# A change to a kernel

A Trainium2 kernel in raw Bass. Each change is traced through the code before it is run; then its result is given, and at the end why.

## The inputs

From the reference program:

~~~python
D_MODEL = 1024
BATCH = 1
SEQ = 256
DEPTH = 1
GRID_W = 64
CTX_LEN = 256
N_MIXERS = 2
A_HEADS = 4
A_DK = 128
A_DV = 256
N_DIR = 2
CHUNK = 64
D_FF = 2816
EPS = 1e-6
A_PROJ = 2 * A_HEADS * A_DK + A_HEADS * A_DV + D_MODEL + 2 * N_DIR * A_HEADS
N_A = sum(1 for i in range(DEPTH) if i % N_MIXERS == 0)
N_B = DEPTH - N_A
DEPTH_2 = 2
N_A_LAYERS = DEPTH_2 // 2
N_B_LAYERS = DEPTH_2 - N_A_LAYERS
N_SUBLAYERS = 3
GLA_HEADS = 4
GLA_DK = D_MODEL // 2 // GLA_HEADS
GLA_DV = D_MODEL // GLA_HEADS
GLA_GATE_RANK = 16
GLA_TAU = 16.0
GLA_CHUNK = 64
MLA_HEADS = 8
QK_NOPE = 128
QK_ROPE = 64
V_HEAD = 128
KV_LORA = 256
Q_LORA = 384
ROPE_THETA = 10000.0
Q_BLOCK = 128
MAX_POS_OFFSET = 1024
_drawn_inputs = setup_inputs
def setup_inputs(seed=0):
    out = dict(first_inputs(seed))
    for name, value in second_inputs(seed + 1).items():
        if name != "x":
            out[name + "_2"] = value
    return out
def setup_inputs(seed=0):
    import zlib
    import numpy as np
    out = dict(_drawn_inputs(seed))
    spreads = {}
    factors = {'g_ffn': 3.145,
     'a_head_gain': 5.197,
     'f_b_conv': 8.0,
     'kv_cond_b_2': 8.0,
     'mla_g_q_2': 3.983}
    for name, (base, spread) in spreads.items():
        noise = np.random.default_rng([zlib.crc32(name.encode()), seed]).standard_normal(out[name].shape)
        drawn = base * np.exp(spread * noise) if base else spread * noise
        out[name] = __import__('jax').numpy.asarray(drawn.astype(out[name].dtype))
    for name, factor in factors.items():
        out[name] = (out[name] * factor).astype(out[name].dtype)
    return out
~~~

## The kernel

This version passes the check below. Parts that the changes do not touch are left out, as marked.

~~~python
import concourse.bass as bass
from concourse import mybir
from contextlib import ExitStack
import numpy as np
D, SEQ, FF = 1024, 256, 2816
P = 128
DT = D // P
FT = FF // P
HEADS, DK, DV, CHUNK = 4, 128, 256, 64
MLA_HEADS, ROPE, Q_LORA = 8, 64, 384
EPS = 1e-6
TILES = 16
CW = TILES * P
# ... lines 14 to 19 left out
N_CHUNKS = C_FFN[-1] + FFN_CHUNKS
EARLY = [C_FFN[1], C_GLA, C_FFN[2], C_FFN[3], C_FFN[4], C_KV + 1]
NORMAL = [c for c in range(N_CHUNKS) if c not in EARLY and c - 1 not in EARLY]
STREAM = list(range(N_CHUNKS))
# ... lines 24 to 28 left out
FIRST_MODS = 16
N_UNITS = N_MOD - FIRST_MODS
COND_UNITS = M_COND[0] - FIRST_MODS
RAW_SLOTS, HI_SLOTS = 5, 4
# ... lines 33 to 56 left out
def build(nc, w_stream, m_stream, w_gup, xT, ctxT, c_cols, c_row, c2_row, cols_d, const_d,
          pos_d, out_d):
    f32, f32r, i32 = mybir.dt.float32, mybir.dt.float32r, mybir.dt.int32
    ALU, ACT, AX = mybir.AluOpType, mybir.ActivationFunctionType, mybir.AxisListType
    LN_EXP = "natural_log_exp_and_others"
    ctx = ExitStack()
    with ctx:
# ... lines 64 to 66 left out
        def sem(name):
            if name not in sems:
                sems[name] = ctx.enter_context(nc.semaphore(name))
            return sems[name]
        raw = sb("raw", [P, RAW_SLOTS, CW])
# ... lines 72 to 75 left out
        X = sb("X", [P, 2, D])
        hh = sb("hh", [P, DT, 2, SEQ], f32r)
        hhi, hlo = hh[:, :, 0], hh[:, :, 1]
# ... lines 79 to 108 left out
        mrow = at("mrow", 4, [4, FIRST_MODS * P])
        hid_hi = at("hid_hi", 8, [P, FT, SEQ], f32r)
        hid_lo = at("hid_lo", 8 + FT, [P, FT, SEQ], f32r)
        XF = at("XF", 36, [P, DT, SEQ])
# ... lines 113 to 155 left out
        SQF = at("SQF", 52, [P, DT, SEQ])
# ... lines 157 to 167 left out
        banks = ctx.enter_context(nc.psum_tensor("bank", [P, 8, 512], f32))
        bank = [banks[:, b] for b in range(8)]
# ... lines 170 to 176 left out
        ident, ones = cst("ident"), cst("ones")
        cb2, crow = cst("sel"), cst("madd")
        s_raw = [sem(f"raw_loaded{j}") for j in range(RAW_SLOTS)]
        s_hi, s_lo, s_pe = sem("chunk_rounded"), sem("chunk_rest"), sem("chunk_used")
# ... lines 181 to 184 left out
        def w_hi(c, a, b):
            if c in EARLY or c - 1 in EARLY:
                return whx[:, int(c not in EARLY), a:b]
            return whi[:, hi_slot(c), a:b]
        def hi_free(c):
            if c in EARLY or c - 1 in EARLY:
                n = EARLY.index(c if c in EARLY else c - 1)
                return ((s_pe, C_FFN[0] + FT + 8), (s_pe, C_FFN[1] + FT + 8), (s_st, 3 * HEADS),
                        (s_pe, C_FFN[2] + FT + 8), (s_pv, MLA_HEADS), (s_pe, C_FFN[3] + FT + 8))[n]
            n = NORMAL.index(c) - HI_SLOTS
            return (s_pe, NORMAL[n] + 1) if n >= 0 else None
        def w_lo(c, a, b):
            return wlo[:, c % RAW_SLOTS, a:b]
        units, units_ahead = [0], {}
        THIRD = COND_UNITS + 2
        def unit_slot(u):
            return u % 2 if u < THIRD else (2, 0, 1)[(u - THIRD) % 3]
        def unit_ahead(u):
            return next((v for v in range(u - 1, -1, -1) if unit_slot(v) == unit_slot(u)),
                        COND_UNITS - 1 if u == THIRD else None)
        def unit_loads(u):
# ... lines 206 to 211 stand in the diff
            act.wait_ge(s_raw[c % RAW_SLOTS], 16 * (c // RAW_SLOTS + 1))
            if hi_free(c):
                act.wait_ge(*hi_free(c))
            nc.scalar.activation(w_hi(c, 0, CW), raw[:, c % RAW_SLOTS], ACT.Copy).then_inc(s_hi, 1)
        def act_half_split(act, c, half):
            if half == 0:
                act.wait_ge(s_raw[c % RAW_SLOTS], 16 * (c // RAW_SLOTS + 1))
                if hi_free(c):
                    act.wait_ge(*hi_free(c))
            a, b = half * D, half * D + D
            ins = nc.scalar.activation(w_hi(c, a, b), raw[:, c % RAW_SLOTS, a:b], ACT.Copy)
            if half:
                ins.then_inc(s_hi, 1)
        def dve_split(dve, c):
            if c >= N_CHUNKS:
                return
            units_ahead[c] = units[0]
            dve.wait_ge(s_hi, c + 1)
            nc.vector.tensor_tensor(w_lo(c, 0, CW), raw[:, c % RAW_SLOTS], w_hi(c, 0, CW).bitcast(f32),
                                    ALU.subtract).then_inc(s_lo, 1)
        def mm(out, lhsT, rhs, start):
            return nc.tensor.matmul(out, lhsT, rhs, start=start, stop=True, skip_group_check=True)
        def mm3(out, c, s, rhi, rlo, start):
            wh, wl = w_hi(c, s * P, (s + 1) * P), w_lo(c, s * P, (s + 1) * P)
            mm(out, wh, rhi, start)
            mm(out, wh, rlo, False)
            return mm(out, wl, rhi, False)
        def mm3w(out, c, w, hi, lo, start):
            wh, wl = w_hi(c, w, w + 512), w_lo(c, w, w + 512)
            mm(out, hi, wh, start)
            mm(out, hi, wl, False)
            return mm(out, lo, wh, False)
        def mm3p(out, c, k, hi, lo, start):
            out = out.rearrange("p (c m n) -> p c m n", c=2, m=2)
            wh, wl = [w.rearrange("p c (m k n) -> p c m k n", m=2, k=DT)[:, :, :, k]
                      for w in (whx if c in EARLY else whi[:, hi_slot(c):hi_slot(c) + 2], wlo[:, c % RAW_SLOTS:c % RAW_SLOTS + 2])]
            mm(out, hi, wh, start)
            mm(out, hi, wl, False)
            return mm(out, lo, wh, False)
        def mm2(out, c, s, both, start):
            mm(out, w_hi(c, s * P, (s + 1) * P), both.rearrange("p a n -> p (a n)"), start)
            return mm(out[:, 0:SEQ], w_lo(c, s * P, (s + 1) * P), both[:, 0], False)
        s_h = sem("input_tile_split")
        s_hhi = sem("input_tile_rounded")
        def pe_pair(pe, c, bk, hi=hhi, lo=hlo, last=True, wait=None, between=None):
            pe.wait_ge(s_lo, c + 1)
            for m in range(2):
                if m and between:
                    between()
                for k in range(DT):
                    if m == 0 and wait is not None:
                        pe.wait_ge(s_h, wait + k + 1)
# ... lines 264 to 278 stand in the diff
                for g in range(4):
                    k = k0 + g
                    ins = mm3w(o, c, g * 512, his[n](k), los[n](k), k == 0)
            ins.then_inc(s_pe, 1)
        s_yb = sem("out_group_ready")
        GROUPS = [(t, h) for t in range(2) for h in range(2)]
        def out_bank(t, h):
            return bank[2 * t + h][:]
# ... lines 287 to 291 left out
        def pe_out_chunk(pe, c, k0, hi, lo, first, fourth=None):
            for g in range(2):
                for t, h in GROUPS:
                    if fourth is not None and (t, h, g) == (1, 1, 0):
                        pe.wait_ge(*fourth)
                    ins = mm3w(out_bank(t, h), c, g * D + h * 512, tok(hi, k0 + g, t), tok(lo, k0 + g, t),
# ... lines 298 to 302 left out
        def pe_out_last(pe, c0, k0, hi, lo, order=TAIL, first=lambda: None, second=lambda: None, mid=None):
            for i, n in order:
                t, h = GROUPS[i]
# ... lines 306 to 318 left out
        def pe_out_long(pe, c0, k0, hi, lo, ready=lambda n: None, pre=lambda half: None):
            for i, n in LONG_TAIL:
                t, h = GROUPS[i]
                if (i, n) == (0, n):
                    pe.wait_ge(s_lo, c0 + n + 1)
# ... lines 324 to 326 left out
                for g in range(2):
                    k = k0 + 2 * n + g
                    ins = mm3w(out_bank(t, h), c0 + n, g * D + h * 512, tok(hi, k, t), tok(lo, k, t), False)
# ... lines 330 to 334 left out
        s_sq, s_stat, s_rstd, s_ln = sem("squares"), sem("mean_square"), sem("rstd"), sem("log_mean_square")
        NORMS = [8, 8] + [2] * 4 + [2] + [3]
        N_X1, N_CTX, N_GHEAD, N_KVL, N_QL = 0, 1, 2, 6, 7
        def sq(n):
            return SQF if n < N_KVL else SQL
        def act_squares(act, n, src, wait=None, table=True):
            if table:
                act.preload_act_table_set(LN_EXP)
            for j in range(NORMS[n]):
                if wait is not None:
                    act.wait_ge(*wait(j))
# ... lines 346 to 351 stand in the diff
                pe.wait_ge(s_ln, n)
            for j in range(NORMS[n]):
                pe.wait_ge(s_sq, before + j + 1)
                ins = mm(bank[7][:, (n % 2) * SEQ:(n % 2 + 1) * SEQ], ones, sq(n)[:, j], j == 0)
            ins.then_inc(s_stat, 1)
        def act_rstd(act, n, dim):
            act.wait_ge(s_stat, n + 1)
            if n:
                act.wait_ge(s_rstd, n)
            nc.scalar.activation(lnt[:], bank[7][:, (n % 2) * SEQ:(n % 2 + 1) * SEQ], ACT.Ln, bias=eps[:, 0:1],
                                 scale=1.0 / dim).then_inc(s_ln, 1)
            act.wait_ge(s_ln, n + 1)
# ... lines 364 to 368 left out
        def link(dve, ins):
            vsteps[0] += 1
            ins.then_inc(s_vstep, 1)
            dve.wait_ge(s_vstep, vsteps[0])
# ... lines 373 to 380 left out
        for _name in ("x1", "ctx", "f0", "f1", "gla", "f2", "f3", "kv", "mla", "f4"):
            MODULATED[_name] = _n
            _n += 8 if _name in ("x1", "ctx") else 4 if _name == "kv" else 11
        def dve_modulate(dve, n, A, sh, stage, src, hi=hhi, lo=hlo):
            u0 = U[stage]
            dve.wait_ge(s_rstd, n + 1)
            for j in range(DT + 1):
                if j < DT:
                    if u0 or j >= 3:
                        dve.wait_ge(s_h, u0 + max(j - 2, 0))
                    nc.vector.scalar_tensor_tensor(out=T[:, j % 3], in0=src[:, j], scalar=A(j), in1=rs(n),
                                                   op0=ALU.mult, op1=ALU.mult).then_inc(s_t, 1)
                if j:
                    k = j - 1
                    dve.wait_ge(s_hhi, u0 + k + 1)
# ... lines 396 to 406 stand in the diff
            _n += 4 if _name == "kv" else 8 if _name in ("x1", "ctx", "lstm_y", "gla_y", "mla_y") else 12
        PIECES = ((0, 2), (2, 4), (4, 6), (6, 8))
        def first_ready(name, k):
            return U[name] + k // 2 + 1
        def second_ready(name, k):
            return U[name] + len(PIECES) + k + 1
# ... lines 413 to 435 left out
        def xrow(t, h):
            return X[:, t, h * 512:(h + 1) * 512]
# ... lines 438 to 444 left out
        def pe_pre(pe, pre, t, halves=(0, 1)):
            for half in halves:
                pe.wait_ge(s_xn, 4 * PRES.index(pre) + 2 * t + half + 1)
                for j in range(4 * half, 4 * half + 4):
# ... lines 449 to 452 left out
                    nc.tensor.transpose(turned(t, j), XN[:, j * P:(j + 1) * P], ident).then_inc(s_tpn, 1)
        def pe_turn_out(pe, t):
            for j in range(DT):
                if j % 4 == 0:
                    pe.wait_ge(s_xu, XU["f4"] + 2 * t + j // 4 + 1)
                nc.tensor.transpose(bank[(6, 4)[t] + j // 4][:, (j % 4) * P:(j % 4 + 1) * P],
                                    X[:, t, j * P:(j + 1) * P], ident).then_inc(s_tpn, 1)
# ... lines 460 to 462 left out
        def dve_half(dve, n):
            dve.wait_ge(s_xsq, OTHERS.index(n) + 1)
            nc.vector.tensor_scalar(uu[:, n:n + 1], ss[:, n, 0:1], 1.0 / D, EPS, ALU.mult, ALU.add).then_inc(s_uu, 1)
# ... lines 466 to 468 left out
        def act_row_rstd(act, n, src, wait, out=False, between=None):
# ... lines 470 to 489 left out
        def act_turned_out(act, t):
            act.wait_ge(s_tpn, turned_from(None) + 8 * t + 8)
            nc.scalar.activation(OUT[:, 4:8, t * P:(t + 1) * P], four(bank[(7, 5)[t]][:]), ACT.Copy).then_inc(s_fo, 1)
# ... lines 493 to 551 left out
        def act_scaled(act, name, t, tiles):
            m0, _, q = PRE[name]
            p0 = turned_from("f3" if name == "kv" else name)
            act.wait_ge(s_h, U[name] + (2 if name == "kv" else len(PIECES)) * t)
# ... lines 556 to 561 left out
        def dve_scaled(dve, name, tiles):
            m0, _, q = PRE[name]
            dve.wait_ge(s_tpn, turned_from(name) + bank_turned(0, tiles[-1]))
# ... lines 565 to 568 left out
        def dve_first_piece(dve, name, i):
# ... lines 570 to 575 left out
            nc.vector.tensor_copy(part(hhi), TX[:, a:b]).then_inc(s_hhi, 1)
            dve.wait_ge(s_hhi, U[name] + i + 1)
            nc.vector.tensor_tensor(part(hlo), TX[:, a:b], part(hhi).bitcast(f32), ALU.subtract).then_inc(s_h, 1)
# ... lines 579 to 588 left out
        def dve_kv_piece(dve, t, b):
            t0, u0 = MODULATED["kv"] + 2 * t, U["kv"] + 2 * t
# ... lines 591 to 593 left out
            dve.wait_ge(s_hhi, u0 + b + 1)
            nc.vector.tensor_tensor(part(klo), TX[:, 4 * b:4 * b + 4], part(khi).bitcast(f32),
                                    ALU.subtract).then_inc(s_h, 1)
        def dve_second_tiles(dve, name):
            t0, u0 = MODULATED[name] + 3, U[name] + len(PIECES)
            for j in range(DT + 1):
                if j < DT:
                    dve.wait_ge(s_t, t0 + j + 1)
                    nc.vector.tensor_copy(tok(hhi, j, 1), TX[:, j]).then_inc(s_hhi, 1)
                if j:
                    k = j - 1
                    dve.wait_ge(s_hhi, u0 + k + 1)
                    nc.vector.tensor_tensor(tok(hlo, k, 1), TX[:, k], tok(hhi, k, 1).bitcast(f32),
                                            ALU.subtract).then_inc(s_h, 1)
# ... lines 608 to 621 left out
        def dve_update(dve, stage, t, behind=lambda h: None):
# ... lines 623 to 625 left out
            for h in range(2):
                dve.wait_ge(s_tw, twc[0] - 1 + h)
                if stage in PLAIN:
                    nc.vector.tensor_tensor(xrow(t, h), xrow(t, h), TW[:, h], ALU.add).then_inc(s_xu, 1)
# ... lines 630 to 633 left out
                else:
                    n = rn("post", stage, t)
                    dve.wait_ge(s_rr, n + 1)
                    nc.vector.scalar_tensor_tensor(out=xrow(t, h), in0=TW[:, h], scalar=rr[:, n:n + 1],
                                                   in1=xrow(t, h), op0=ALU.mult, op1=ALU.add).then_inc(s_xu, 1)
                behind(h)
            if stage == "f0":
# ... lines 641 to 646 left out
                nc.vector.scalar_tensor_tensor(out=uu[:, nf:nf + 1], in0=ss[:, nf, 1:2], scalar=1.0 / D,
                                               in1=uu[:, nf:nf + 1], op0=ALU.mult, op1=ALU.add).then_inc(s_uu, 1)
                dve.wait_ge(s_uu, OTHERS.index(nf) + 1)
                nc.vector.scalar_tensor_tensor(out=uu[:, np_:np_ + 1], in0=uu[:, nf:nf + 1], scalar=EPS,
                                               in1=uu[:, np_:np_ + 1], op0=ALU.mult, op1=ALU.add).then_inc(s_uu, 1)
# ... lines 652 to 695 left out
        def act_gate_row(act, stage, banks):
# ... lines 697 to 700 left out
            for h in range(2):
                nc.scalar.activation(crow[:, h * 512:(h + 1) * 512], bank[banks[h]][:], ACT.Copy).then_inc(s_crow, 1)
# ... lines 703 to 714 left out
        def dve_mod_bias(dve, a, b):
            dve.wait_ge(s_mused, b - FIRST_MODS)
# ... lines 717 to 721 left out
        def dve_gate_coef(dve, stage):
            if stage in PLAIN:
                a = 16 if stage == "lstm" else 40
                dve.wait_ge(s_mused, a + 8 - FIRST_MODS)
                nc.vector.tensor_tensor(mod[:, a:a + 8], mod[:, a:a + 8], cols[:, a:a + 8], ALU.add).then_inc(s_cgo, 1)
# ... lines 727 to 744 left out
        def mcol(a):
            return lambda j: mod[:, a + j:a + j + 1]
# ... lines 747 to 756 left out
        def pe_down_pair(pe, c):
            for t in range(2):
                for d in range(2):
                    if t == 0:
                        pe.wait_ge(s_lo, c + d + 1)
# ... lines 762 to 770 left out
        def pe_ffn(pe, f):
            c0, name = C_FFN[f], f"f{f}"
            pe.wait_ge(s_lo, c0 + 2)
            for t in range(2):
                for k in range(DT):
                    pe.wait_ge(s_h, second_ready(name, k) if t else first_ready(name, k))
# ... lines 777 to 793 left out
            for t in range(2, FT):
                pe.wait_ge(s_lo, c0 + t + 1)
# ... lines 796 to 812 left out
            if f == 3:
                pe.wait_ge(s_h, U["kv"] + 4)
# ... lines 815 to 817 left out
            for d in range(2 if f == 0 else 0, last):
                pe.wait_ge(s_lo, c0 + FT + d + 1)
# ... lines 820 to 827 left out
            if f > 2:
                pe.wait_ge(s_lo, c0 + FT + last + 2)
# ... lines 830 to 843 left out
        def act_ffn(act, f, rows=lambda t: None, after=()):
# ... lines 845 to 847 left out
            nc.scalar.activation(TW[:, 0], bank[4][:], ACT.Copy).then_inc(s_ub, 1)
# ... lines 849 to 853 left out
            nc.scalar.activation(TW[:, 1], bank[5][:], ACT.Copy).then_inc(s_ub, 1)
# ... lines 855 to 862 left out
            def part(t):
# ... lines 864 to 867 left out
                nc.scalar.activation(GU[:, t % 2], banks[:, b:b + 2, SEQ:], ACT.Copy).then_inc(s_part, 1)
            for t in range(FT):
# ... lines 870 to 890 left out
                nc.scalar.activation(hid_hi[:, t], T[:, t % 3], ACT.Copy).then_inc(s_hidhi, 1)
# ... lines 892 to 913 left out
        def dve_ffn(dve, f, after_up=lambda t: None, after=()):
            c0, after = C_FFN[f], dict(after)
            def parts(t):
# ... lines 917 to 920 left out
            def rest(t):
                dve.wait_ge(s_hidhi, FT * f + t + 1)
                nc.vector.tensor_tensor(hid_lo[:, t], T[:, t % 3], hid_hi[:, t].bitcast(f32),
                                        ALU.subtract).then_inc(s_hid, 1)
            for t in range(FT):
# ... lines 926 to 937 left out
                if f == 0:
# ... lines 939 to 942 left out
                    nc.vector.scalar_tensor_tensor(out=CG[:, 64:256], in0=gate[:, 0:192], scalar=w[0], in1=CG[:, 64:256],
                                                   op0=ALU.mult, op1=ALU.add).then_inc(s_cstep, 1)
                    dve.wait_ge(s_cstep, 2 * t + 2)
                    nc.vector.scalar_tensor_tensor(out=CG[:, 0:192], in0=gate[:, 64:256], scalar=w[2], in1=CG[:, 0:192],
                                                   op0=ALU.mult, op1=ALU.add).then_inc(s_conv, 1)
                if t:
                    rest(t - 1)
                if f == 0 and 0 < t < FT - 1:
                    parts(t + 1)
                dve.wait_ge(s_silu, FT * f + t + 1)
                if t == 0:
                    dve.wait_ge(s_h, U["kv"] + 4 if f == 3 else U[f"f{f}"] + 12)
# ... lines 955 to 965 left out
            rest(FT - 1)
            for d in range(FT // 2):
                dve_split(dve, c0 + FT + d + 2)
                mods(dve, DOWN_UNITS[f][d])
                if d in after:
                    after[d]()
        s_in = [sem(f"inputs_loaded{j}") for j in range(8)]
        s_gup, s_c2 = sem("gla_gate_weights_loaded"), sem("second_c_loaded")
# ... lines 974 to 979 stand in the diff
        s_eps = sem("eps_set")
        s_qk, s_vb = sem("qk_bank_read"), sem("v_bank_read")
        s_gr = sem("gates_read")
        s_ga, s_gd = sem("gate_exp_ln"), sem("gate_rows")
        s_uT, s_uc = sem("u_columns"), sem("u_columns_read")
        s_os, s_sg = sem("o_bank_read"), sem("o_sigmoid")
        s_s = sem("qk_scores")
        s_arg, s_e = sem("decay_exponents"), sem("decay_weights")
        s_p, s_num, s_rc = sem("weighted_scores"), sem("head_rows"), sem("denominators_inverted")
        s_y0, s_y1, s_yr = sem("first_direction_scaled"), sem("directions_added"), sem("head_rows_rstd")
        s_yn, s_yt = sem("head_rows_normalised"), sem("head_rows_turned")
        s_y = sem("gated_tile")
        EXPS = 6
        def row_bank(t, d):
# ... lines 994 to 1023 stand in the diff
                if a >= 3:
                    pe.wait_ge(s_qk, a - 2)
                pe_pair(pe, c + 3 + j, 4 + a % 3, *(((hhi, hlo), (chi, clo))[n]), n == 1)
            keys(0, 0)
            pe.wait_ge(s_lo, c + 3)
            pe.wait_ge(s_ln, 2)
            for n, hi, lo in ((1, hhi, hlo), (0, chi, clo)):
                for k in range(DT):
                    if n == 0:
                        pe.wait_ge(s_h, U["ctx"] + k + 1)
                    ins = mm3(bank[7][:, n * SEQ:(n + 1) * SEQ], c + 2, k, hi[:, k], lo[:, k], k == 0)
# ... lines 1035 to 1038 left out
            tiles = [(chi, clo, 0), (chi, clo, 1), (hhi, hlo, 0), (hhi, hlo, 1)]
            his = [lambda k, b=b, t=t: b[:, k, t * P:(t + 1) * P] for b, _, t in tiles]
            los = [lambda k, b=b, t=t: b[:, k, t * P:(t + 1) * P] for _, b, t in tiles]
            def values(j):
                pe_wide(pe, c + 5 + j, 4 * (j % 2), [bank[b + 4 * (j // 2)][:] for b in range(4)], his, los)
            pe.wait_ge(s_xc, 4)
# ... lines 1045 to 1048 left out
            def rows(h):
                if h:
                    pe.wait_ge(s_e, EXPS * h - 1)
                for d in range(2):
                    q = (d * 4 + h) * P
                    ins = mm(bank[2][:, d * SEQ:(d + 1) * SEQ], cst("sel")[0:36, q:q + P], mt[:], True)
# ... lines 1055 to 1085 left out
            def out_chunk(j):
                pe.wait_ge(s_lo, c + 14 + j)
                pe.wait_ge(s_h, U["lstm_y"] + 2 * j + 2)
                if j < 2:
                    pe_out_chunk(pe, c + 13 + j, 2 * j, hhi, hlo, j == 0, None if j else (s_y, 2 * HEADS - 2))
            pe.wait_ge(s_in[5], 16)
# ... lines 1092 to 1129 left out
            out_chunk(1)
            pe.wait_ge(s_y1, 2 * HEADS)
            pe_gate_row(pe, "lstm", (5, 6))
            pe_out_last(pe, c + 15, 4, hhi, hlo, HEAD_TAIL, lambda: out_chunk(2), lambda: out_chunk(3))
        def act_lstm(act):
            c = C_LSTM
            act.wait_ge(s_in[0], 16)
# ... lines 1137 to 1167 stand in the diff
            def values_read(half):
                act.wait_ge(s_pe, c + 7 + 2 * half)
                for b in (1, 3):
                    nc.scalar.activation(V[:, b, 2 * half:2 * half + 2, 0:DV],
                                         bank[b + 4 * half][:].rearrange("p (h v) -> p h v", h=2), ACT.Copy)\
                        .then_inc(s_vb, 1)
            for j in range(9):
# ... lines 1175 to 1195 left out
            def gate_read(j):
                act.wait_ge(s_pe, c + 9 + j + 1)
                nc.scalar.activation(flat(OS[:, 2 * j:2 * j + 2]), bank[3][:], ACT.Copy).then_inc(s_os, 1)
# ... lines 1199 to 1213 left out
            def round_head(h):
                for j in (2 * h, 2 * h + 1):
                    act.wait_ge(s_y, j + 1)
                    nc.scalar.activation(hhi[:, j], T[:, j % 4], ACT.Copy).then_inc(s_hhi, 1)
# ... lines 1218 to 1246 left out
            act.preload_act_table_set(LN_EXP)
# ... lines 1248 to 1264 left out
        def dve_lstm(dve):
            c = C_LSTM
            nc.vector.memset(eps[:], EPS)
            nc.vector.memset(c4[:].bitcast(f32), 0.0).then_inc(s_eps, 1)
            nc.vector.memset(gi[:], 0.0)
            nc.vector.memset(ut[:], 0.0)
            nc.vector.memset(mt[:], 0.0)
            nc.vector.memset(th[:], 0.0)
# ... lines 1273 to 1288 stand in the diff
            nc.vector.tensor_tensor(modc[:], pm[:, 1], cols[:, 0:FIRST_MODS], ALU.add)
# ... lines 1290 to 1295 stand in the diff
            for j in range(2):
                dve.wait_ge(s_pe, c + j + 1)
# ... lines 1298 to 1306 stand in the diff
            link(dve, nc.vector.tensor_scalar(g_all[:], bank[7][:], col("b_gate"), None, ALU.add))
            nc.vector.tensor_copy(gi[0:4], g_all[0:4])
            nc.vector.tensor_copy(two(gi[32:36]), two(g_all[32:36])[:, :, ::-1])
            nc.vector.tensor_copy(gf[0:4], g_all[64:68])
            nc.vector.tensor_copy(two(gf[32:36]), two(g_all[96:100])[:, :, ::-1]).then_inc(s_gr, 1)
            for j in range(2):
# ... lines 1313 to 1321 left out
            link(dve, nc.vector.scalar_tensor_tensor(out=gf[:], in0=gf[:], scalar=0.0, in1=ga[:], op0=ALU.min,
                                                     op1=ALU.subtract))
            link(dve, nc.vector.tensor_tensor_scan(g_all[0:36], ones[0:36, 0:1].to_broadcast([36, 512]), gf[:], 0.0,
                                                   ALU.mult, ALU.add))
            link(dve, nc.vector.tensor_tensor(gi[:], gi[:], g_all[0:36], ALU.subtract))
            link(dve, nc.vector.tensor_tensor_scan(gf[:], gi[:], gi[:], 0.0, ALU.max, ALU.max))
            nc.vector.tensor_tensor(ga[:], gf[:], g_all[0:36], ALU.add).then_inc(s_gr, 1)
# ... lines 1329 to 1340 left out
            def values_read(half):
                if half == 0:
                    nc.vector.memset(V[:, :, :, DV:], 1.0)
                dve.wait_ge(s_pe, c + 7 + 2 * half)
                for b in (0, 2):
                    nc.vector.tensor_copy(V[:, b, 2 * half:2 * half + 2, 0:DV],
                                          bank[b + 4 * half][:].rearrange("p (h v) -> p h v", h=2)).then_inc(s_vb, 1)
# ... lines 1348 to 1383 left out
            def directions(h, t):
                u = 2 * h + t
                dve.wait_ge(s_y0, u + 1)
                nc.vector.scalar_tensor_tensor(out=YA[:, t], in0=row_bank(t, 1)[:, 0:DV], scalar=den[:, u, 1:2],
                                               in1=YA[:, t], op0=ALU.mult, op1=ALU.add).then_inc(s_y1, 1)
# ... lines 1389 to 1394 left out
            def gated(h):
                dve.wait_ge(s_yt, h + 1)
                dve.wait_ge(s_sg, 1)
                if h >= 2:
                    dve.wait_ge(s_h, U["lstm_y"] + 2 * h - 2)
# ... lines 1400 to 1403 left out
            def rest_head(h):
                for v in range(2):
                    j = 2 * h + v
                    dve.wait_ge(s_hhi, U["lstm_y"] + j + 1)
                    nc.vector.tensor_tensor(hlo[:, j], T[:, j % 4], hhi[:, j].bitcast(f32), ALU.subtract)\
                        .then_inc(s_h, 1)
            dve.wait_ge(s_in[5], 16)
# ... lines 1411 to 1515 left out
        def pe_gla(pe):
            c = C_GLA
            pe.wait_ge(s_lo, c + 2)
            for t in range(2):
                for k in range(DT):
                    pe.wait_ge(s_h, second_ready("gla", k) if t else first_ready("gla", k))
# ... lines 1522 to 1528 left out
            pe.wait_ge(s_lo, c + 3)
# ... lines 1530 to 1564 left out
            def updates(h):
# ... lines 1566 to 1568 left out
                for n in range(3):
                    half = slice(64 * (n % 2), 64 * (n % 2) + 64)
# ... lines 1571 to 1590 left out
            def out_chunk(j):
                pe.wait_ge(s_lo, c + 14 + j)
                pe.wait_ge(s_h, U["gla_y"] + 2 * j + 2)
# ... lines 1594 to 1620 left out
            pe_out_long(pe, c + 14, 2, hhi, hlo, lambda n: pe.wait_ge(s_h, U["gla_y"] + 2 * n + 4),
                        lambda half: pe_pre(pe, "f2", 0, (half,)))
        flat = lambda x: x.rearrange("p a b -> p (a b)")
        def act_gla(act):
# ... lines 1625 to 1629 left out
            nc.scalar.activation(GV[:, 0, 0:512], bank[4][:], ACT.Copy).then_inc(s_gvb, 1)
            act_split(act, c + 3)
            act.wait_ge(s_pe, c + 2)
            nc.scalar.activation(GV[:, 1, 0:512], bank[5][:], ACT.Copy).then_inc(s_gvb, 1)
# ... lines 1634 to 1652 left out
            def keys_read(h):
# ... lines 1654 to 1656 left out
                nc.scalar.activation(flat(kut[h % 2][:]), bank[1][:, 0:SEQ], ACT.Copy).then_inc(s_kut, 1)
# ... lines 1658 to 1663 left out
            def round_head(h):
                for j in (2 * h, 2 * h + 1):
                    act.wait_ge(s_y, 2 * HEADS + j + 1)
                    nc.scalar.activation(hhi[:, j], T[:, j % 2], ACT.Copy).then_inc(s_hhi, 1)
# ... lines 1668 to 1691 left out
        def dve_gla(dve):
# ... lines 1693 to 1742 left out
            def states(h):
# ... lines 1744 to 1747 left out
                for n in range(1, 3):
                    dve.wait_ge(s_st, 3 * h + n)
                    nc.vector.scalar_tensor_tensor(out=ST[h % 2][:, n], in0=ST[h % 2][:, n - 1],
                                                   scalar=eb4[:, 4 * h + n, CHUNK - 1:CHUNK],
                                                   in1=upd(n), op0=ALU.mult, op1=ALU.add).then_inc(s_st, 1)
            def finish_head(h):
                dve.wait_ge(s_rstd, N_GHEAD + h + 1)
                dve.wait_ge(s_r, 4)
                dve.wait_ge(s_h, U["gla_y"] + 2 * h)
# ... lines 1757 to 1763 left out
                for v in range(2):
                    j = 2 * h + v
                    dve.wait_ge(s_hhi, U["gla_y"] + j + 1)
                    nc.vector.tensor_tensor(hlo[:, j], T[:, v], hhi[:, j].bitcast(f32), ALU.subtract)\
                        .then_inc(s_h, 1)
# ... lines 1769 to 1804 left out
        def act_latent(act, l0, n, hi=lhi):
            for j in range(n):
                act.wait_ge(s_lt, l0 + j + 1)
                nc.scalar.activation(hi[:, j], T[:, j], ACT.Copy).then_inc(s_lhi, 1)
        def dve_latent(dve, l0, n, norm, g, srcs, hi=lhi, lo=llo):
# ... lines 1810 to 1813 left out
            for j in range(n):
                dve.wait_ge(s_lhi, l0 + j + 1)
                nc.vector.tensor_tensor(lo[:, j], T[:, j], hi[:, j].bitcast(f32), ALU.subtract).then_inc(s_l, 1)
# ... lines 1817 to 1860 left out
        def pe_kv(pe):
# ... lines 1862 to 1865 left out
            pe.wait_ge(s_h, U["mla"] + 12)
            pe_pair(pe, DQ, 2)
            pe.wait_ge(s_lo, KEYS + 1)
# ... lines 1869 to 1874 left out
            pe.wait_ge(s_lo, DQ_UQ + 1)
# ... lines 1876 to 1888 left out
        def act_kv(act):
# ... lines 1890 to 1895 left out
            for b in (1, 3):
                nc.scalar.activation(flat(KN[:, 2 * b:2 * b + 2]), bank[KEY_BANKS[b]][:], ACT.Copy).then_inc(s_kn, 1)
# ... lines 1898 to 1902 left out
            for t, half, b in VALUE_BANKS[1::2]:
                nc.scalar.activation(VM[:, t, half * 512:(half + 1) * 512], bank[b][:], ACT.Copy).then_inc(s_vm, 1)
        def dve_kv(dve):
# ... lines 1906 to 1925 left out
            for t, half, b in VALUE_BANKS[0::2]:
                nc.vector.tensor_copy(VM[:, t, half * 512:(half + 1) * 512], bank[b][:]).then_inc(s_vm, 1)
        def mla_out(h):
            return halves(QUERY_BANKS[h % 4])[h // 4]
        def pe_mla(pe):
# ... lines 1931 to 1934 left out
            for j, s0, count in ((DQ_UQ, 8, 2), (UQ1, 0, 5), (UQ2, 0, 5)):
                pe.wait_ge(s_lo, j + 1)
# ... lines 1937 to 1966 left out
            def values(h):
                pe.wait_ge(s_ptr, h + 1)
                pe.wait_ge(s_qn, h % 4 + 1)
                if h >= 4:
                    pe.wait_ge(s_h, U["mla_y"] + h - 3)
# ... lines 1972 to 1974 left out
                mm(o[:, P:], v(1), PT[:, h % 2, 2 * P:], False).then_inc(s_pv, 1)
# ... lines 1976 to 1988 left out
            pe.wait_ge(s_lo, c + 1)
            for g in range(2):
                for t, half in GROUPS[2:] + GROUPS[:2]:
                    if g == 0 and (t, half) != (1, 1):
                        pe.wait_ge(s_h, U["mla_y"] + (7 + half if t == 0 else 6))
# ... lines 1994 to 1996 left out
        def act_mla(act):
            c = C_MLA_OUT
            act_split(act, UQ2)
            for b in range(4):
# ... lines 2001 to 2003 left out
                nc.scalar.activation(flat(QN[:, 2 * b:2 * b + 2]), bank[QUERY_BANKS[b]][:], ACT.Copy).then_inc(s_qn, 1)
            def round_head(h):
                act.wait_ge(s_pv, h + 1)
                nc.scalar.activation(hhi[:, h], mla_out(h), ACT.Copy).then_inc(s_hhi, 1)
# ... lines 2008 to 2015 left out
            for h in range(MLA_HEADS):
# ... lines 2017 to 2021 left out
                nc.scalar.activation(PT[:, h % 2], bank[6][:, 0:3 * P], ACT.Copy).then_inc(s_ptr, 1)
# ... lines 2023 to 2031 left out
        def dve_mla(dve):
# ... lines 2033 to 2038 left out
            def softmax(h):
# ... lines 2040 to 2043 left out
                nc.vector.scalar_tensor_tensor(out=s, in0=bank[(5, 4)[h % 2]][:, 0:3 * P], scalar=(P + ROPE) ** -0.5,
                                               in1=cst("amask"), op0=ALU.mult, op1=ALU.add).then_inc(s_scr, 1)
# ... lines 2046 to 2051 left out
            def rest_head(h):
                dve.wait_ge(s_hhi, U["mla_y"] + h + 1)
                nc.vector.tensor_tensor(hlo[:, h], mla_out(h), hhi[:, h].bitcast(f32), ALU.subtract).then_inc(s_h, 1)
# ... lines 2055 to 2120 left out
        def _(sp):
            sp.dma_start(ccol[:], c_cols).then_inc(s_in[0], 16)
            unit = [0]
            def rows(n):
                for u in range(unit[0], min(n, N_UNITS)):
                    if unit_ahead(u) is not None:
                        sp.wait_ge(s_mused, unit_ahead(u) + 1)
                    sp.dma_start(unit_row(u), m_stream[u]).then_inc(s_mod[unit_slot(u)], 16)
                    unit[0] = u + 1
            def chunks(a, b):
# ... lines 2131 to 2137 stand in the diff
                    rows(ahead + (3 if ahead >= COND_UNITS else 2))
# ... lines 2139 to 2147 stand in the diff
            chunks(12, N_CHUNKS)
            rows(N_UNITS)
            for t in range(2):
                for b in range(2):
                    sp.wait_ge(s_fo, 2 * t + 2)
                    sp.dma_start(out_d[:, 4 * b:4 * b + 4, t * P:(t + 1) * P],
                                 OUT[:, 4 * b:4 * b + 4, t * P:(t + 1) * P]).then_inc(s_out, 16)
            sp.wait_ge(s_out, 64)
        @block.gpsimd
        def _(pool):
            pool.wait_ge(s_lo, C_LSTM + 1)
            pool.dma_start(cb[:], c_row.partition_broadcast(P)).then_inc(s_in[4], 16)
# ... lines 2160 to 2167 left out
def _by_output(w):
    return _tiles(w).reshape(P, -1, CW).transpose(1, 0, 2)
def _by_input(w):
    return _tiles(w).transpose(0, 2, 1, 3).reshape(P, -1, CW).transpose(1, 0, 2)
def _wide(w):
    k, m = w.shape
    return w.reshape(k // P, P, m // 512, 512).transpose(1, 2, 0, 3).reshape(P, -1, CW).transpose(1, 0, 2)
# ... lines 2175 to 2209 left out
def kernel(**inputs):
# ... lines 2211 to 2246 left out
    w_stream = np.ascontiguousarray(np.concatenate(stream, axis=0))
# ... lines 2248 to 2276 left out
~~~

## The check

Each version is built for the chip and then run in the instruction-level simulator with its race detector on. The run must end, and the outputs must be finite and agree with the reference within bounds. A version can fail by a data race, a semaphore race, a deadlock, NaN or inf, wrong values, a read of memory that it has not written, or a refusal by the build. The simulator fills memory that was never written with NaN and refuses most reads of bytes that still belong to an earlier tile.

## Change 1, to the kernel above

~~~diff
--- before.py
+++ after.py
@@ -206,6 +206,27 @@
             return sum(unit_slot(v) == unit_slot(u) for v in range(u + 1))
         def unit_row(u):
             return cb[:] if unit_slot(u) == 2 else mring[:, unit_slot(u)]
+        HALF = CW // 2
+        s_rawh = {c: sem(f"raw_half_loaded{c}") for c in (0, DT - 1)}
+        s_hih, s_loh = sem("chunk_half_rounded"), sem("chunk_half_rest")
+        def act_first_half(act, c):
+            if c in s_rawh:
+                act.wait_ge(s_rawh[c], 16)
+            else:
+                act.wait_ge(s_raw[c % RAW_SLOTS], 16 * (c // RAW_SLOTS + 1))
+            if hi_free(c):
+                act.wait_ge(*hi_free(c))
+            nc.scalar.activation(w_hi(c, 0, HALF), raw[:, c % RAW_SLOTS, 0:HALF], ACT.Copy).then_inc(s_hih, 1)
+        def act_second_half(act, c):
+            act.wait_ge(s_raw[c % RAW_SLOTS], 16 * (c // RAW_SLOTS + 1))
+            nc.scalar.activation(w_hi(c, HALF, CW), raw[:, c % RAW_SLOTS, HALF:], ACT.Copy).then_inc(s_hi, 1)
+        def dve_halves(dve, c):
+            units_ahead[c] = units[0]
+            for half, (rounded, rest) in enumerate(((s_hih, s_loh), (s_hi, s_lo))):
+                a = half * HALF
+                dve.wait_ge(rounded, c + 1)
+                nc.vector.tensor_tensor(w_lo(c, a, a + HALF), raw[:, c % RAW_SLOTS, a:a + HALF],
+                                        w_hi(c, a, a + HALF).bitcast(f32), ALU.subtract).then_inc(rest, 1)
         def act_split(act, c):
             if c >= N_CHUNKS:
                 return
@@ -264,15 +285,28 @@
                     ins = mm3(bank[bk][:, m * SEQ:(m + 1) * SEQ], c, m * DT + k, hi[:, k], lo[:, k], k == 0)
             if last:
                 ins.then_inc(s_pe, 1)
-        def pe_first_chunks(pe, u0, parts):
-            for k in range(DT):
-                pe.wait_ge(s_h, u0 + k + 1)
-                for c, b, tiles in parts:
-                    for m in range(tiles):
-                        ins = mm3(b[:, m * SEQ:(m + 1) * SEQ], c, m * DT + k, hhi[:, k], hlo[:, k],
-                                  k == 0 and m == 0)
-                    if k == DT - 1:
-                        ins.then_inc(s_pe, 1)
+        def pe_first_chunks(pe, u0, c):
+            def high(k, n):
+                for m in range(2):
+                    w = w_hi(c + n, (m * DT + k) * P, (m * DT + k + 1) * P)
+                    mm(bank[4 + n][:, m * SEQ:(m + 1) * SEQ], w, hhi[:, k], k == 0 and m == 0)
+                    mm(bank[4 + n][:, m * SEQ:(m + 1) * SEQ], w, hlo[:, k], False)
+            pe.wait_ge(s_hi, c + 1)
+            for k in range(DT + 2):
+                if k < DT:
+                    pe.wait_ge(s_h, u0 + k + 1)
+                    high(k, 0)
+                if k == 2:
+                    pe.wait_ge(s_hi, c + 2)
+                if k >= 2:
+                    high(k - 2, 1)
+            for n in range(2):
+                pe.wait_ge(s_lo, c + n + 1)
+                for k in range(DT):
+                    for m in range(2):
+                        ins = mm(bank[4 + n][:, m * SEQ:(m + 1) * SEQ],
+                                 w_lo(c + n, (m * DT + k) * P, (m * DT + k + 1) * P), hhi[:, k], False)
+                ins.then_inc(s_pe, 1)
         def pe_wide(pe, c, k0, outs, his, los):
             pe.wait_ge(s_lo, c + 1)
             for n, o in enumerate(outs):
@@ -346,6 +380,22 @@
                 if n and j == 0:
                     act.wait_ge(s_stat, n)
                 nc.scalar.activation(sq(n)[:, j], src(j), ACT.Square).then_inc(s_sq, 1)
+        s_pair = sem("squares_paired")
+        def act_first_squares(act):
+            act.wait_ge(s_in[3], 16)
+            for j in range(0, DT, 4):
+                nc.scalar.activation(SQF[:, j:j + 4], XF[:, j:j + 4], ACT.Square).then_inc(s_sq, 4)
+        def dve_first_pairs(dve):
+            for j in (0, 4):
+                dve.wait_ge(s_sq, j + 4)
+                ins = nc.vector.tensor_tensor(SQF[:, j:j + 2], SQF[:, j:j + 2], SQF[:, j + 2:j + 4], ALU.add)
+            link(dve, ins)
+            nc.vector.tensor_tensor(SQF[:, 0:2], SQF[:, 0:2], SQF[:, 4:6], ALU.add).then_inc(s_pair, 1)
+        def pe_first_stat(pe):
+            pe.wait_ge(s_pair, 1)
+            for j in range(2):
+                ins = mm(bank[7][:, 0:SEQ], ones, SQF[:, j], j == 0)
+            ins.then_inc(s_stat, 1)
         def pe_stat(pe, n):
             before = sum(NORMS[:n])
             if n:
@@ -396,11 +446,12 @@
                     nc.vector.scalar_tensor_tensor(out=lo[:, k], in0=T[:, k % 3], scalar=sh(k),
                                                    in1=hi[:, k].bitcast(f32), op0=ALU.add,
                                                    op1=ALU.subtract).then_inc(s_h, 1)
-        def act_modulate(act, sh, stage, hi=hhi):
+        def act_modulate(act, sh, stage, hi=hhi, between=lambda j: None):
             t0 = MODULATED[stage]
             for j in range(DT):
                 act.wait_ge(s_t, t0 + j + 1)
                 nc.scalar.activation(hi[:, j], T[:, j % 3], ACT.Identity, bias=sh(j)).then_inc(s_hhi, 1)
+                between(j)
         U, _n = {}, 0
         for _name in ("x1", "ctx", "lstm_y", "f0", "f1", "gla", "gla_y", "f2", "f3", "kv", "mla", "mla_y", "f4"):
             U[_name] = _n
@@ -974,6 +1025,7 @@
         s_out = sem("output_stored")
         s_bc = sem("decay_rows_broadcast")
         s_scol, s_c4h, s_c4 = sem("c_silu"), sem("c_rounded"), sem("c_split")
+        s_mg, s_mrow2 = sem("first_mods_group"), sem("last_mods_rows")
         s_mrow, s_mT, s_mm0 = sem("first_mods_rows"), sem("first_mods_columns"), sem("first_mods_read")
         s_xt, s_xc = sem("x_tokens_transposed"), sem("x_tokens_copied")
         s_cb = sem("c_rows_silu")
@@ -994,30 +1046,41 @@
             return bank[4 + 2 * t + d]
         def turned_bank(h):
             return bank[3 if h < HEADS - 1 else 4]
+        X_BANKS = (4, 5, 6, 0)
         def pe_lstm(pe):
             c = C_LSTM
+            def turn_x(n):
+                t, h = GROUPS[n]
+                for j in range(4):
+                    ins = nc.tensor.transpose(bank[X_BANKS[n]][:, j * P:(j + 1) * P],
+                                              XF[:, 4 * h + j, t * P:(t + 1) * P], ident)
+                ins.then_inc(s_xt, 1)
             pe.wait_ge(s_c4, 1)
             for k in range(DT):
                 if k == 4:
                     pe.wait_ge(s_in[6], 16)
-                    pe_stat(pe, N_X1)
-                pe.wait_ge(s_lo, k + 1)
+                    pe.wait_ge(s_in[3], 16)
+                    for n in range(3):
+                        turn_x(n)
+                    pe_first_stat(pe)
                 for g in range(4):
+                    if g % 2 == 0:
+                        pe.wait_ge((s_loh, s_lo)[g // 2], k + 1)
                     mm(bank[g][:], c4[:, k], w_hi(k, g * 512, (g + 1) * 512), k == 0)
                     ins = mm(bank[g][:], c4[:, k], w_lo(k, g * 512, (g + 1) * 512), False)
+                    if k == DT - 1 and g < 3:
+                        ins.then_inc(s_mg, 1)
                 ins.then_inc(s_pe, 1)
-            pe.wait_ge(s_mrow, 4)
-            for m in range(FIRST_MODS):
-                ins = nc.tensor.transpose(bank[4][:, 4 * m:4 * m + 4], mrow[:, m * P:(m + 1) * P], ident[0:4, 0:4])
+            for g in range(4):
+                pe.wait_ge((s_mrow, s_mrow2)[g // 2], g % 2 + 1)
+                for m in range(4 * g, 4 * g + 4):
+                    ins = nc.tensor.transpose(bank[7][:, SEQ + 4 * m:SEQ + 4 * m + 4], mrow[:, m * P:(m + 1) * P],
+                                              ident[0:4, 0:4])
             ins.then_inc(s_mT, 1)
-            for t in range(2):
-                for j in range(DT):
-                    ins = nc.tensor.transpose(out_bank(t, j // 4)[:, (j % 4) * P:(j % 4 + 1) * P],
-                                              XF[:, j, t * P:(t + 1) * P], ident)
-            ins.then_inc(s_xt, 1)
+            turn_x(3)
+            pe.wait_ge(s_xc, 3)
+            pe_first_chunks(pe, U["x1"], c)
             pe.wait_ge(s_mm0, 1)
-            pe.wait_ge(s_lo, c + 2)
-            pe_first_chunks(pe, U["x1"], [(c, bank[4], 2), (c + 1, bank[5], 2)])
             pe_stat(pe, N_CTX)
             def keys(j, n):
                 a = 2 + 2 * j + n
@@ -1137,31 +1200,37 @@
             nc.scalar.activation(scol[:], ccol[:], ACT.Silu).then_inc(s_scol, 1)
             act.wait_ge(s_scol, 1)
             act.wait_ge(s_eps, 1)
+            act.preload_act_table_set(LN_EXP)
             for n in range(2):
                 nc.scalar.activation(c4[:, :, 2 * n:2 * n + 1], scol[:, :, n:n + 1], ACT.Copy).then_inc(s_c4h, 1)
+            def halves_of(j):
+                act_first_half(act, j)
+                act_second_half(act, j)
+            def x_tokens(n):
+                act.wait_ge(s_xt, n + 1)
+                t, h = GROUPS[n]
+                nc.scalar.activation(xrow(t, h), bank[X_BANKS[n]][:], ACT.Copy).then_inc(s_xc, 1)
             for j in range(4):
-                act_split(act, j)
-            act_squares(act, N_X1, lambda j: XF[:, j], lambda j: (s_in[3], 16), False)
-            act_split(act, 4)
-            act_split(act, 5)
-            act_split(act, 6)
-            act_split(act, 7)
-            act_split(act, c)
-            act_split(act, c + 1)
-            act.wait_ge(s_pe, 8)
-            for g in range(2):
-                nc.scalar.activation(mrow[:, g * 512:(g + 1) * 512], bank[g][0:4], ACT.Copy).then_inc(s_mrow, 1)
-            act.preload_act_table_set(LN_EXP)
+                halves_of(j)
+            act_first_squares(act)
+            x_tokens(0)
+            halves_of(4)
+            x_tokens(1)
+            for j in range(5, 8):
+                halves_of(j)
             act_rstd(act, N_X1, D)
-            act_modulate(act, mcol(0), "x1")
+            act_first_half(act, c)
+            for g in (2, 3):
+                act.wait_ge(*((s_mg, 3) if g == 2 else (s_pe, DT)))
+                nc.scalar.activation(mrow[:, g * 512:(g + 1) * 512], bank[g][0:4], ACT.Copy).then_inc(s_mrow2, 1)
+            act_second_half(act, c)
+            act_modulate(act, mcol(0), "x1", between=lambda j: act_split(act, c + 1) if j == 0 else None)
             act_split(act, c + 2)
             act_squares(act, N_CTX, lambda j: XC[:, j], lambda j: (s_in[2], 16), False)
             act_split(act, c + 3)
             act_rstd(act, N_CTX, D)
             act_modulate(act, lambda j: modc[:, j:j + 1], "ctx", chi)
-            act.wait_ge(s_xt, 1)
-            for t in range(2):
-                nc.scalar.activation(xrow(t, 1), out_bank(t, 1), ACT.Copy).then_inc(s_xc, 1)
+            x_tokens(3)
             act.wait_ge(s_in[4], 16)
             nc.scalar.activation(cb[:], cb[:], ACT.Silu).then_inc(s_cb, 1)
             act.preload_act_table_set(LN_EXP)
@@ -1273,16 +1342,19 @@
             dve.wait_ge(s_c4h, 2)
             nc.vector.tensor_tensor(c4[:, :, 1:4:2], scol[:], c4[:, :, 0:4:2].bitcast(f32), ALU.subtract)\
                 .then_inc(s_c4, 1)
-            for j in range(c + 1):
-                dve_split(dve, j)
-            dve.wait_ge(s_pe, 8)
-            for g in range(2, 4):
+            for j in range(DT):
+                dve_halves(dve, j)
+                if j == 3:
+                    dve_first_pairs(dve)
+                    dve.wait_ge(s_xt, 3)
+                    nc.vector.tensor_copy(xrow(1, 0), bank[X_BANKS[2]][:]).then_inc(s_xc, 1)
+            for g in range(2):
+                dve.wait_ge(s_mg, g + 1)
                 nc.vector.tensor_copy(mrow[:, g * 512:(g + 1) * 512], bank[g][0:4]).then_inc(s_mrow, 1)
-            dve_split(dve, c + 1)
             dve.wait_ge(s_in[1], 16)
             dve.wait_ge(s_mT, 1)
             nc.vector.tensor_reduce(CG[:, 0:2 * FIRST_MODS],
-                                    bank[4][:, 0:4 * FIRST_MODS].rearrange("p (m t) -> p m t", t=2), AX.X, ALU.add)\
+                                    bank[7][:, SEQ:SEQ + 4 * FIRST_MODS].rearrange("p (m t) -> p m t", t=2), AX.X, ALU.add)\
                 .then_inc(s_mm0, 1)
             dve.wait_ge(s_mm0, 1)
             pm = CG[:, 0:2 * FIRST_MODS].rearrange("p (m t) -> p t m", t=2)
@@ -1290,6 +1362,8 @@
             link(dve, nc.vector.tensor_tensor(mod[:, 0:FIRST_MODS], pm[:, 0], cols[:, 0:FIRST_MODS], ALU.add))
             dve_coef_pre(dve, 1, 8, col("g_mix", 0, 8))
             dve_modulate(dve, N_X1, cq(1), mcol(0), "x1", XF)
+            dve_split(dve, c)
+            dve_split(dve, c + 1)
             dve_coef_pre(dve, 0, 8, col("g_mix", 0, 8), modc)
             dve_split(dve, c + 2)
             dve_split(dve, c + 3)
@@ -1298,9 +1372,6 @@
                 nc.vector.tensor_copy(flat(Q[:, 2 * j:2 * j + 2]), bank[4 + j][:]).then_inc(s_qk, 1)
             dve_modulate(dve, N_CTX, cq(0), lambda j: modc[:, j:j + 1], "ctx", XC, chi, clo)
             nc.vector.memset(gf[:], 0.0)
-            dve.wait_ge(s_xt, 1)
-            for t in range(2):
-                nc.vector.tensor_copy(xrow(t, 0), out_bank(t, 0)).then_inc(s_xc, 1)
             two = lambda x: x.rearrange("p (a b) -> p a b", a=2)
             dve_split(dve, c + 4)
             dve.wait_ge(s_pe, c + 3)
@@ -2131,7 +2202,12 @@
                 for c in range(a, b):
                     if c >= RAW_SLOTS:
                         sp.wait_ge(s_pe, c - RAW_SLOTS + 1)
-                    sp.dma_start(raw[:, c % RAW_SLOTS], w_stream[STREAM[c]]).then_inc(s_raw[c % RAW_SLOTS], 16)
+                    a = 0
+                    if c in s_rawh:
+                        a = HALF
+                        sp.dma_start(raw[:, c % RAW_SLOTS, 0:a], w_stream[STREAM[c], :, 0:a]).then_inc(s_rawh[c], 16)
+                    sp.dma_start(raw[:, c % RAW_SLOTS, a:], w_stream[STREAM[c], :, a:])\
+                        .then_inc(s_raw[c % RAW_SLOTS], 16)
                     if c in EARLY and c not in (C_GLA, C_FFN[2], C_KV + 1):
                         continue
                     ahead = units_ahead[c - 2] if c > DT + 3 else -2
@@ -2139,9 +2215,9 @@
             chunks(0, 4)
             sp.dma_start(XF[:], xT).then_inc(s_in[3], 16)
             sp.dma_start(con[:, 0:2 * P], const_d[:, 0:2 * P]).then_inc(s_in[6], 16)
-            chunks(4, 6)
+            chunks(4, 8)
             sp.dma_start(cols[:], cols_d).then_inc(s_in[1], 16)
-            chunks(6, 10)
+            chunks(8, 10)
             sp.dma_start(XC[:], ctxT).then_inc(s_in[2], 16)
             chunks(10, 12)
             sp.dma_start(con[:, 2 * P:], const_d[:, 2 * P:]).then_inc(s_in[5], 16)
~~~

### Trace

1. The diff, hunk by hunk.
 - Helpers: adds `s_rawh` for chunks 0 and 7, plus `s_hih` and `s_loh`, and splits w_hi/w_lo writes at column 1024.
 - `pe_first_chunks`: high parts wait on `s_hi`, low parts follow on `s_lo`; banks 4 and 5.
 - Squares: two ACT instructions with `then_inc(s_sq, 4)`, DVE pair adds in SQF, `s_pair`, and a two-matmul statistic in bank 7[0:256].
 - `act_modulate` gains `between`; `s_mg` and `s_mrow2` are added.
 - `pe_lstm`: x transposes go to banks 4, 5, 6, 0; mrow transposes move from bank 4 to bank 7[256:320].
 - `act_lstm`: new order; `act_rstd` now precedes the mrow copies of g 2 and 3, and the LN_EXP preload moves up.
 - `dve_lstm`: halves, pairs, one x copy, mrow copies g 0 and 1, reduce from bank 7, `dve_split(c)` after modulate.
 - SP: half DMAs for chunks 0 and 7; `cols` load after chunk 7.

2. Are the half loads safe? Chunk 0 sends columns 0:1024 to `s_rawh[0]` and 1024: to `s_raw[0]`. Chunk 7 does the same in slot 2, where `s_raw[2]` reaches 32, and `act_second_half` waits 16*(7//5+1) = 32. Each semaphore has one DMA in flight. Reassigning `a` inside `range(a, b)` is harmless, since the range is already built. Chunk 5 still waits `s_pe` 1, and PE raises that only after `s_loh` 1 and `s_lo` 1, so both subtracts have read the slot.

3. Do the chunk counts line up? `s_hi` gets 8 from chunks 0..7, the 9th from `act_second_half(act, c)`, the 10th from `act_split(act, c + 1)` in `between`. With c = 8, `pe.wait_ge(s_hi, c + 1)` = 9 and `c + 2` = 10. `s_hih` ends at 9, and DVE uses at most 8 of it. `dve_split(dve, c)` waits `s_hi` 9; ACT is strict FIFO and the second half follows the first. At middle trip k = 3 PE waits `s_loh` 4, then at g = 2 `s_lo` 4. These agree.

4. Is there a circular wait? PE at k = 4 needs `s_in[3]`, `s_in[6]` and `s_pair`. `s_pair` follows DVE chunk 3 and ACT's squares, which need only `s_in[3]`, issued after chunks(0, 4). ACT's `x_tokens(0)` needs `s_xt` 1, which PE sends before waiting on `s_pair`. Chunk 9 needs `s_pe` 5, reached before any wait on it. The modulate loop needs `s_mT`, which needs `s_mrow` 2 and `s_mrow2` 2; ACT supplies the latter before modulating. No cycle appears.

5. Squares: 0:2 gains 2:4, 4:6 gains 6:8, `link` waits for the second add, then 0:2 gains 4:6. The sum covers all eight tiles. The first pair add precedes the second on the same engine, and its result is read only after `link`'s wait. `s_sq` reaches 8, matching `NORMS[0]`. An engine increment of 4 stands beside the Trainium skill's summary (its quick reference) that compute semaphores go by 1; nothing printed shows a refusal, so this stays a small doubt.

6. Accumulation in banks 4 and 5: `k == 0 and m == 0` starts each bank once. The bits of the second 256 columns are cleared with it, so m = 1 overwrites first and then adds. The low pass uses start False. The values are right.

7. Banks for x. Groups 0, 1, 2 go to banks 4, 5, 6, read by ACT, ACT, DVE, three `s_xc` increments in all. PE waits `s_xc` 3 before writing 4 and 5; the later key write in bank 6 lies behind the same wait. Could `x_tokens(3)` supply one of the three? ACT reaches it after modulating from `s_t`, which DVE raises after its own x copy, so no. Bank 0 takes group 3 after `s_mrow` 1, when DVE has read it; the printed `pe.wait_ge(s_xc, 4)` stands ahead of the values chunks.

8. Bank 7 is the new shared place. `pe_first_stat` writes columns 0:256 and raises `s_stat` to 1. `act_rstd(act, N_X1, D)` reads them: `nc.scalar.activation(lnt[:], bank[7][:, ...], ACT.Ln, ...)` with `.then_inc(s_ln, 1)`. PE then writes `bank[7][:, SEQ + 4 * m:SEQ + 4 * m + 4]`, partitions 0..127, in the same bank and all quadrants. Does anything put the transposes after the Ln read?

9. For g = 0, PE waits `s_mrow` 1; for g = 1, `s_mrow` 2. Both come from DVE: `dve.wait_ge(s_mg, g + 1)`, then the copy. `s_mg` is PE's own. DVE's last ACT dependence before that is `s_hi` 8, raised by the rounding of chunk 7's second half, which ACT issues before `act_rstd`. So the chain ends one ACT instruction too early. Only g = 2 waits `s_mrow2`, whose copies stand behind the Ln. The first eight transposes therefore have no order against the Ln read. No `s_ln` wait stands between `pe_first_stat` and them.

10. Could durations close it? After `s_hi` 8, DVE runs a 1024-column subtract and a 512-column copy before PE may start, while Ln covers 256 columns, so an actual overlap looks unlikely. That is timing, not a semaphore order, and the race detector asks for the latter.

11. Do disjoint columns excuse it? The Trainium skill's PSUM page says TensorE writing and ScalarE reading one bank in one 32-partition quadrant collide even at disjoint columns, and it asks for guards by bank. The kernel's own waits follow that. `pe_stat` waits `s_ln` n though statistic n lies in the other half from n - 1. In `pe_mla`, head h >= 4 waits `s_h, U["mla_y"] + h - 3`, the end of reading head h - 4, which holds the other half of the same bank.

12. Two further bank 7 users: the DVE reduce waits `s_mT`, raised after g = 3 and thus after Ln. `pe_stat(pe, N_CTX)` stands after `s_mm0` 1 and waits `s_ln` 1. Both are ordered. The old code kept the mrow transposes in bank 4, away from Ln.

13. Weighing: counts, sums and progress hold. What remains is the bank 7 pair, Ln read against the mrow transposes of g 0 and 1, missing an order on every schedule. The forecast is a data race of the bank-conflict kind; the residual doubt is a detector that compares bytes only or real overlap.

Verdict before the run: it fails with a data race (chance of passing: 22 in 100).

### Result

The version failed with a data race.

~~~text
PsumBankConflict: PSUM bank conflict (core 0): PE WRITE(bank) and the earlier Activation READ(bank) both use PSUM bank 7, partitions 0-31, and nothing orders them: the earlier instruction is Activation instruction #24 and engine PE is only synchronized with Activation instructions through #23.
Prior Instruction I-8165 : ACT Activation wait:S[mean_square]>=1 out=[dt.float32@lnt_set:[[256, 128], [1, 256]]] in=[dt.float32@bank_set+3584:[[4096, 128], [1, 256]], dt.float32@eps_set:[[1, 128], [1, 1]], 0.0009765625, 0] func=ActivationFunctionType.Ln  update:S[log_mean_square]++1
Current Instruction I-215 :  PE Matmult wait:S[first_mods_rows]>=1 out=[dt.float32@bank_set+3840:[[4096, 128], [1, 4]]] in=[dt.float32@con_set:[[3200, 4], [1, 4]], dt.float32@mrow_51_set:[[2048, 4], [1, 128]]] start_tensor_calc=True stop_tensor_calc=True is_transpose=True tile_size=(32, 128) tile_position=(0, 0) 
~~~

## Trying a fix

Steps 8 and 9 found it: Activation #24 is the `ACT.Ln` read of `bank[7]` columns 0:256 in `act_rstd(act, N_X1, D)`, and PE I-215 is an mrow transpose behind `first_mods_rows` >= 1. PE's order reaches only Activation #23, one short of the Ln. PE must wait `s_ln` 1 before the first transpose.

~~~diff
--- before.py
+++ after.py
@@ -1072,4 +1072,5 @@
                         ins.then_inc(s_mg, 1)
                 ins.then_inc(s_pe, 1)
+            pe.wait_ge(s_ln, 1)
             for g in range(4):
                 pe.wait_ge((s_mrow, s_mrow2)[g // 2], g % 2 + 1)
~~~

`s_ln` reaches 1 when the Ln completes, so every bank 7 transpose follows that read. ACT reaches it with `s_stat` 1 from trip k = 4 and chunk loads that need at most `s_pe` 3, so no cycle arises. The second `s_ln` increment follows the first on ACT, so the count is safe. Bank 7 columns and tile values stay unchanged. The remaining risk is a second fault behind the first, perhaps in buffers whose placement is left out. Chance of passing: 85 in 100.

The patched version passed the check.

The pass confirms that ordering the `mrow` transposes behind the Ln read ends the conflict and hides no second fault from this check; the patched version was not run on a chip. `pe.wait_ge(s_ln, 1)` cures the fault. It gives up only an overlap of Ln with the transposes of `g` 0 and 1 that the shared bank does not allow. Keeping those transposes in a bank with no pending reader would be another place, not tested.

## Why change 1 failed

The deciding rule is the one that the message states and step 11 draws from the Trainium skill's PSUM page: accesses by two engines to one bank and quadrant need an order, disjoint columns included. Before the change the `mrow` transposes wrote bank 4, so the Ln read had bank 7 to itself until `pe_stat(pe, N_CTX)`, which waits `s_ln` 1.

On a chip an overlap would raise `PSUM_COLLISION` and could spoil the read. Whether it occurs depends on timing: a 1024-column DVE subtract follows #23 while Ln covers 256 columns, so it looks unlikely (not run).

The trace in hindsight. The forecast was right. Steps 8, 9 and 11 decided it and hold in their conclusion: the chain through `s_hi` 8 "ends one ACT instruction too early", and disjoint columns do not excuse the pair.

One sentence of step 9 is false as written: not only `g` 2 waits on `s_mrow2`, since `(s_mrow, s_mrow2)[g // 2]` makes `g` 3 wait for `s_mrow2` 2 as well. The conclusion for `g` 0 and 1 is untouched.

The result settles the doubt of step 13 about a detector that compares bytes only. The patched version keeps `then_inc(s_sq, 4)` and passes, so the doubt in step 5 about an increment of 4 closes for this check. Step 10's estimate of durations stays not run. The trace named no second fault, and the passing run showed none.

To carry over. When a change moves a PSUM write into a bank and 32-partition quadrant that a different engine reads or writes earlier, in the same columns or in others, follow the writer's waits back to the last instruction of that engine they cover, and see that the earlier access itself is included. A wait met by the instruction just before that access on the engine's queue does not cover it.
